# A change to a kernel

A Trainium2 kernel in raw Bass. Each change is traced through the code before it is run; then its result is given, and at the end why.

## The inputs

From the reference program:

~~~python
D_MODEL = 2048
BATCH = 1
SEQ = 256
DEPTH = 1
ATTN_WIDTH = D_MODEL // 2
CONV_WIDTH = D_MODEL - ATTN_WIDTH
D_MIX = ATTN_WIDTH + CONV_WIDTH
DIFF_HEAD_DIM = 64
N_DIFF_HEADS = ATTN_WIDTH // (2 * DIFF_HEAD_DIM)
CONV_KERNEL = 31
Q_BLOCK = 128
PEER_HEADS = 8
PEER_KEYS = 128
N_EXPERTS = PEER_KEYS * PEER_KEYS
PEER_TOPK = 16
PEER_KEY_DIM = 256
PEER_TOK_BLOCK = 64
EPS = 1e-6
IN_COLS = 3 * ATTN_WIDTH + 2 * CONV_WIDTH
kernel_name = "hybrid_diffattn_conformer_peer_block"
_drawn_inputs = setup_inputs
def setup_inputs(seed: int = 0) -> dict:
    key = jax.random.key(seed)
    ks = jax.random.split(key, 24)
    D = D_MODEL
    f32 = jnp.float32
    nrm = lambda k, shape, s: jax.random.normal(k, shape, f32) * s
    gain = lambda k, shape: 1.0 + nrm(k, shape, 0.05)
    return {
        "x": nrm(ks[0], (BATCH, SEQ, D), 1.0),
        "c": nrm(ks[1], (BATCH, D), 1.0),
        "w_ada": nrm(ks[2], (DEPTH, D, 6 * D), 0.2 * D ** -0.5),
        "b_ada": nrm(ks[3], (DEPTH, 6 * D), 0.01),
        "g_pre_mix": gain(ks[4], (DEPTH, D)),
        "g_post_mix": gain(ks[5], (DEPTH, D)),
        "g_pre_ffn": gain(ks[6], (DEPTH, D)),
        "g_post_ffn": gain(ks[7], (DEPTH, D)),
        "w_in": nrm(ks[8], (DEPTH, D, IN_COLS), D ** -0.5),
        "lambda_q1": nrm(ks[9], (DEPTH, DIFF_HEAD_DIM), 0.1),
        "lambda_k1": nrm(ks[10], (DEPTH, DIFF_HEAD_DIM), 0.1),
        "lambda_q2": nrm(ks[11], (DEPTH, DIFF_HEAD_DIM), 0.1),
        "lambda_k2": nrm(ks[12], (DEPTH, DIFF_HEAD_DIM), 0.1),
        "g_subln": gain(ks[13], (DEPTH, 2 * DIFF_HEAD_DIM)),
        "conv_w": nrm(ks[14], (DEPTH, CONV_KERNEL, CONV_WIDTH), CONV_KERNEL ** -0.5),
        "conv_b": nrm(ks[15], (DEPTH, CONV_WIDTH), 0.01),
        "conv_ln_g": gain(ks[16], (DEPTH, CONV_WIDTH)),
        "conv_ln_b": nrm(ks[17], (DEPTH, CONV_WIDTH), 0.01),
        "w_out": nrm(ks[18], (DEPTH, D_MIX, D), D_MIX ** -0.5),
        "peer_wq": nrm(ks[19], (DEPTH, D, PEER_HEADS * PEER_KEY_DIM), D ** -0.5),
        "peer_k1": nrm(ks[20], (DEPTH, PEER_KEYS, PEER_KEY_DIM // 2), (PEER_KEY_DIM // 2) ** -0.5),
        "peer_k2": nrm(ks[21], (DEPTH, PEER_KEYS, PEER_KEY_DIM // 2), (PEER_KEY_DIM // 2) ** -0.5),
        "peer_u": nrm(ks[22], (DEPTH, N_EXPERTS, D), D ** -0.5),
        "peer_v": nrm(ks[23], (DEPTH, N_EXPERTS, D), (PEER_HEADS * PEER_TOPK) ** -0.5),
    }
def setup_inputs(seed=0):
    import zlib
    import numpy as np
    out = dict(_drawn_inputs(seed))
    spreads = {}
    factors = {'g_pre_mix': 3.672,
     'g_post_mix': 4.355,
     'g_post_ffn': 8.0,
     'lambda_q1': 8.0,
     'lambda_k1': 8.0,
     'lambda_k2': 31.777,
     'g_subln': 5.113,
     'conv_b': 8.0,
     'conv_ln_g': 5.733,
     'conv_ln_b': 8.0,
     'lambda_q2': 2.778}
    for name, (base, spread) in spreads.items():
        noise = np.random.default_rng([zlib.crc32(name.encode()), seed]).standard_normal(out[name].shape)
        drawn = base * np.exp(spread * noise) if base else spread * noise
        out[name] = __import__('jax').numpy.asarray(drawn.astype(out[name].dtype))
    for name, factor in factors.items():
        out[name] = (out[name] * factor).astype(out[name].dtype)
    return out
~~~

## The kernel

This version passes the check below. Parts that the changes do not touch are left out, as marked.

~~~python
from contextlib import ExitStack
import math
import concourse.bass as bass
from concourse import mybir
P = 128
D = 2048
T = 256
TD = 192
TS = T - TD
SLICES = P // TS
KC = D // P
HEADS = 8
# ... lines 13 to 16 left out
PEER_HEADS = 8
KEYS = 128
TOPK = 16
# ... lines 20 to 29 left out
PAIRS = HEADS // 2
QK_BLOCKS = 4
SLOTS = 4
EXPERT_BLOCKS = KEYS
def at(i, step, first):
    return first if i is None else i * step + first
class Phase:
    def __init__(self, before, n, per, plain=(), groups=()):
        self.n, self.per, self.plain, self.before, self.groups = n, per, plain, before, groups
# ... lines 39 to 44 left out
        assert self.splits % 2 == 0
    def nth(self, j):
        return self.h + sum(k not in self.plain for k in range(j))
    def count(self, j, i, back=0):
        return at(i, self.splits, self.nth(j) + 1 - back)
PH_WQ = Phase(None, BLOCKS // 4, 8)
PH_UP = Phase(PH_WQ, EXPERT_BLOCKS // 32, 16, groups=tuple(range(22, 30)))
PH_MID = Phase(PH_UP, EXPERT_BLOCKS // 32, 16, plain=(1, 3, 7, 9, 11, 15), groups=(30, 31, 4, 11, 12, 13, 14, 15))
PH_THIRD = Phase(PH_MID, EXPERT_BLOCKS // 32, 16, groups=(5, 6, 7, 8, 9, 10, 16, 17))
PH_LAST = Phase(PH_THIRD, EXPERT_BLOCKS // 32, 16, groups=(0, 1, 2, 3, 18, 19, 20, 21))
PH_DOWN = Phase(PH_LAST, EXPERT_BLOCKS // 8, 16)
U_ORDER = [4 * g + i for ph in (PH_UP, PH_MID, PH_THIRD, PH_LAST) for i in range(4) for g in ph.groups]
assert sorted(U_ORDER) == list(range(EXPERT_BLOCKS))
N_A, N_W = 5 * KC, 2 * KC + 6 * PAIRS
W_QKV, W_OUT = KC, KC + 6 * PAIRS
# ... lines 60 to 69 left out
B_UP = PH_UP.block
B_END = B_UP + EXPERT_BLOCKS
GROUPS = EXPERT_BLOCKS // 4
ROWS = PEER_HEADS * TOPK // SLICES
DOTS_MID_FIRST, DOTS_MID = tuple(range(8, 16)), (1, 2, 5, 6, 9, 10, 13, 14)
DOTS_ROUTE = (0, 1, 3, 4, 5, 6, 8, 9, 11, 12, 13, 14)
N_MID, N_ROUTE = len(DOTS_MID) // 2, len(DOTS_ROUTE) // 2
DOT_ROWS = {PH_MID: 0, PH_THIRD: N_MID * PH_MID.n, PH_LAST: N_MID * PH_MID.n + N_ROUTE * PH_THIRD.n}
# ... lines 78 to 86 stand in the diff
U32 = mybir.dt.uint32
ALU = mybir.AluOpType
ACT = mybir.ActivationFunctionType
AXX = mybir.AxisListType.X
def build_block(nc, x, c, c_row, w_ada, w_gate_f, b_cols, g_cols, rows, w_front, lambdas, g_subln, conv_w,
                conv_vecs, peer_wq, peer_keys, peer_u, u_rows, peer_v, out):
    with ExitStack() as ctx:
# ... lines 94 to 97 left out
        big = sb("big", [P, KEYS * TD + 3 * D])
        routed = big[:, 0:KEYS * TD]
        routed_v = routed.rearrange("p (i t) -> p i t", t=TD)
        routed_by_token = routed.rearrange("p (i t) -> p t i", t=TD)
        def region(start, *shape):
            n = int(math.prod(shape))
            v = big[:, start:start + n]
            if len(shape) == 2:
                v = v.rearrange("p (a b) -> p a b", b=shape[1])
            if len(shape) == 3:
                v = v.rearrange("p (a b c) -> p a b c", b=shape[1], c=shape[2])
            return v
# ... lines 110 to 136 left out
        keysT = region(30080, 2, KEYS)
# ... lines 138 to 140 left out
        s_all = region(12288, 16, 2 * KEYS)
        rt = 0
# ... lines 143 to 147 left out
        st = region(rt, 2, KEYS)
        st2 = region(rt + 256, 2, KEYS)
        cand = region(rt + 512, TOPK, TOPK)
        cand2 = region(rt + 768, TOPK * TOPK)
        picks = region(rt + 1024, 2, TOPK, TOPK)
        v16 = region(rt + 1536, 2, TOPK)
        top16 = region(rt + 1568, TOPK)
        ix16f = region(rt + 1584, 2, TOPK)
        pos_f = region(rt + 1616, 2, TOPK)
        gates = region(rt + 1664, 16, TOPK)
        gate_sum = region(rt + 1920, 16)
        idx = region(rt + 2048, 2, 16, TOPK)
# ... lines 160 to 167 stand in the diff
            pass
        w_low = sb("w_low", [P, RING, UNIT], F32R)
        with nc.sbuf_tensor("early", [P, 5 * D], F32) as early:
            pass
# ... lines 172 to 175 left out
        a_down = a2[:, 0:8 * 2 * TD].rearrange("p (b c) -> p b c", c=2 * TD)
# ... lines 177 to 189 left out
        gsub = sb("gsub", [P, 1])
        x_st = sb("x_st", [P, 2])
        o_st = sb("o_st", [P, 4])
        m_ss, m_st = sb("m_ss", [P, 2, 4]), sb("m_st", [P, 2])
# ... lines 194 to 199 stand in the diff
        token = sb("token", [P, 2])
        row_ix = sb("row_ix", [P, ROWS], U32)
        row_gate, dots, row_act = sb("row_gate", [P, ROWS]), sb("dots", [P, ROWS]), sb("row_act", [P, ROWS])
        dots_now = sb("dots_now", [P, N_ROUTE, 2])
        pair = sel[:, 2 * PUTS:2 * PUTS + TD]
        low = sb("low", [P, TD], F32R)
        ident_r = sb("ident_r", [P, P], F32R)
        tiny = sb("tiny", [P, 32])
        lam_sum, lam_exp, neg_lam = tiny[:, 0:2], tiny[:, 2:4], tiny[:, 4:5]
        mx = [tiny[:, 8:12], tiny[:, 12:16]]
        sums = [tiny[:, 16:20], tiny[:, 20:24]]
        rcp = [tiny[:, 24:28], tiny[:, 28:32]]
# ... lines 212 to 219 stand in the diff
        w_in = [sem(f"w_in{j}") for j in range(SLOTS)]
        mod_used, w_used = sem("mod_used"), sem("w_used")
        c_in, x_in, small_in, bias_in, last_bias_in = (sem("c_in"), sem("x_in"), sem("small_in"), sem("bias_in"),
                                                       sem("last_bias_in"))
# ... lines 224 to 257 left out
        gate_in, gate_exp, sel_ready, sel_step = sem("gate_in"), sem("gate_exp"), sem("sel_ready"), sem("sel_step")
        zeros_made, weights_zero, put_in, weights_put = (sem("zeros_made"), sem("weights_zero"), sem("put_in"),
# ... lines 260 to 263 left out
        expert_made, row_ix_in, row_gate_in = sem("expert_made"), sem("row_ix_in"), sem("row_gate_in")
# ... lines 265 to 284 left out
        def _(sp):
            def bring(ph, i, w, block0=0, after=None):
                for n in range(ph.blocks):
                    block = ph.block + n
                    if block < RING // 2 and i is None:
                        sp.wait_ge(mod_used, N_A - SLOTS + block + 1)
                    else:
                        sp.wait_ge(split_used, at(i, ph.per, 2 * block - RING + 2))
                    src = w[block0 + n] if i is None else \
                        w[bass.ds(i * ph.blocks + block0 + n, 1)].rearrange("o p n -> (o p) n")
                    sp.dma_start(pairs[block % 4], src).then_inc(landed[block % 4], 16)
# ... lines 296 to 298 left out
            sp.dma_start(c_first, c_row.rearrange("(o d) -> o d", o=1)).then_inc(c_in, 16)
            for tt in range(2):
                sp.dma_start(x_tok[:, tt, :], x[tt]).then_inc(x_in, 16)
            def w_load(n):
                if n >= SLOTS:
                    sp.wait_ge(w_used, n - SLOTS + 1)
                sp.dma_start(w_slots[n % SLOTS], w_front[n]).then_inc(w_in[n % SLOTS], 16)
            for n in range(A_GATE):
                if n >= SLOTS:
                    sp.wait_ge(mod_used, n - SLOTS + 1)
# ... lines 309 to 318 stand in the diff
                if j == 1:
                    sp.wait_ge(weights_put, 16 * PUTS)
                    weights_group(0, None)
                    weights_group(1, None)
                if j == 11:
                    sp.wait_ge(at_made, 1)
                    weights_group(2, None)
            def weights_next(j, i):
                if j in (3, 11):
                    g = 1 + j // 8
                    sp.wait_ge(at_made, at(i, 2, g - 1))
                    weights_group(g, i)
            def weights_last(j, i):
                if j == 3:
                    sp.wait_ge(at_made, GROUPS - 2)
                    weights_group(GROUPS - 1, None)
                if j == 7:
                    sp.wait_ge(at_lo, GROUPS // 2)
                    sp.dma_start(x_tok.rearrange("p a b -> p (a b)"), x_saved).then_inc(x2_back, 16)
                    sp.dma_start(gate_f, gate_saved[0, :].partition_broadcast(P)).then_inc(gate_f_back, 16)
            def gate_loads(j, i):
                u = j + PH_WQ.per * (i or 0)
                for g in [g for g in range(KC) if GATE_AT[g] == u]:
                    if g < 2:
                        sp.wait_ge(y_ready, PAIRS)
                    else:
                        sp.wait_ge(ada_used, 2 * (g - 1))
                    sp.dma_start(gate_in_ring[:, g % 2, :], w_gate_f[g]).then_inc(gate_f_in[g % 2], 16)
# ... lines 347 to 350 left out
            for ph, w, block0 in ((PH_UP, peer_u, 0), (PH_MID, peer_u, EXPERT_BLOCKS // 4),
                                  (PH_THIRD, peer_u, EXPERT_BLOCKS // 2), (PH_LAST, peer_u, 3 * EXPERT_BLOCKS // 4)):
                bring(ph, None, w, block0, gate_last if ph is PH_UP else None)
                with sp.Fori(1, ph.n) as i:
                    bring(ph, i, w, block0)
            bring(PH_DOWN, None, peer_v, 0, weights_first)
            with sp.Fori(1, PH_DOWN.n - 1) as i:
                bring(PH_DOWN, i, peer_v, 0, weights_next)
            bring(PH_DOWN, PH_DOWN.n - 1, peer_v, 0, weights_last)
            for n in range(4):
                tt, half = n // 2, slice((n % 2) * UNIT, (n % 2 + 1) * UNIT)
                sp.wait_ge(out_ready, n + 1)
                sp.dma_start(out[tt * P:(tt + 1) * P, half], ff_tok[:, tt, half]).then_inc(out_done, 16)
            sp.wait_ge(out_done, 64)
        @block.gpsimd
        def _(gp):
            gp.memset(ones[:, :], 1.0).then_inc(consts, 1)
            gp.memset(ident[:, :], 0.0).then_inc(pool, 1)
            gp.wait_ge(pool, 1)
            gp.affine_select(out=ident[:, :], in_=ident[:, :], compare_op=ALU.not_equal, fill=1.0, base=0,
                             pattern=[[-1, P]], channel_multiplier=1).then_inc(consts, 1)
            gp.iota(iota[:, :], pattern=[[1, P]], base=0, channel_multiplier=0,
                    allow_small_or_imprecise_dtypes=True).then_inc(consts, 1)
            gp.iota(distm[:, 0:128], pattern=[[-1, 128]], base=0, channel_multiplier=1,
                    allow_small_or_imprecise_dtypes=True).then_inc(pool, 1)
            gp.iota(distm[:, 128:384], pattern=[[-1, 256]], base=128, channel_multiplier=1,
                    allow_small_or_imprecise_dtypes=True).then_inc(pool, 1)
            gp.wait_ge(pool, 3)
            gp.affine_select(out=distm[:, 0:128], in_=distm[:, 0:128], compare_op=ALU.is_ge, fill=FAR, base=0,
                             pattern=[[-1, 128]], channel_multiplier=1).then_inc(consts, 1)
            gp.affine_select(out=distm[:, 128:384], in_=distm[:, 128:384], compare_op=ALU.is_ge, fill=FAR,
                             base=128, pattern=[[-1, 256]], channel_multiplier=1).then_inc(consts, 1)
            gp.memset(upad[:, :, 0:PAD], 0.0).then_inc(consts, 1)
            gp.memset(weights_in[0][:, :, :], 0.0).then_inc(zeros_made, 1)
            for tt in range(2):
                gp.iota(token[:, tt:tt + 1], pattern=[[0, 1]], base=tt * P, channel_multiplier=1,
                        allow_small_or_imprecise_dtypes=True).then_inc(zeros_made, 1)
            gp.memset(acc_gate, 0.0).then_inc(pool, 1)
            gp.wait_ge(pool, 4)
            gp.dma_start(acc_gate[0:1, :], rows[0:1, :]).then_inc(bias_in, 16)
            for n in range(A_GATE, N_A):
                gp.wait_ge(mod_used, max(A_GATE, n - SLOTS + 1))
                gp.dma_start(mod_slots[n % SLOTS], w_ada[n]).then_inc(mod_in[n % SLOTS], 16)
            gp.wait_ge(y_ready, PAIRS)
            gp.memset(acc_last, 0.0).then_inc(pool, 1)
            gp.wait_ge(pool, 5)
            gp.dma_start(acc_last[0:1, :], rows[1:2, :]).then_inc(last_bias_in, 16)
            def gather(n, table, where, done):
# ... lines 399 to 415 stand in the diff
                if n >= 2:
                    gp.wait_ge(row_used, n - 1)
                gather(n, u_rows, got[n % 2], row_in[n % 2])
                for m in range(PUTS_AT[n], PUTS_AT[n + 1]):
                    put_weights(m)
            for n in range(ROWS):
                if n < 2:
                    gp.wait_ge(row_used, ROWS - 1 + n)
                elif n < 4:
                    gp.wait_ge(split_used, PH_DOWN.s)
                    gp.wait_ge(at_made, 1)
                else:
                    gp.wait_ge(v_row_used, n - 3)
                gather(n, v_rows, got[n % 4], v_row_in[n % 4])
        @block.scalar
        def _(act):
# ... lines 432 to 442 left out
            act.activation(tiny[:, 5:6], ones[:, 0:1], ACT.Sqrt).then_inc(x_root, 1)
# ... lines 444 to 469 left out
            def put_qk(p, j):
                e = QK_BLOCKS * p + j
                act.wait_ge(w_used, W_QKV + 6 * p + j + 1)
# ... lines 473 to 475 left out
            def put_v(p):
                act.wait_ge(w_used, W_QKV + 6 * p + 6)
# ... lines 478 to 515 left out
            act.dma_start(g_row, rows[2, :].partition_broadcast(P)).then_inc(g_row_in, 16)
            for p in range(PAIRS):
# ... lines 518 to 532 left out
                else:
                    act.wait_ge(lam_dots, 2)
                    act.activation(lam_exp, lam_sum, ACT.Exp).then_inc(lam_e, 1)
# ... lines 536 to 553 left out
            act.dma_start(g_row, rows[3, :].partition_broadcast(P)).then_inc(g_row_in, 16)
# ... lines 555 to 577 left out
            def hi(ph, j, i):
# ... lines 579 to 581 left out
                if j % 2 == 0:
                    act.wait_ge(landed[s // 2 % 4], at(i, 16 * ph.blocks // 4, 16 * (s // 8 + 1)))
# ... lines 584 to 648 left out
            for j in range(2):
                hi(PH_UP, j, None)
# ... lines 651 to 653 left out
            def whole(b0, i, per):
                act.wait_ge(split_used, at(i, 2 * per, 2 * b0 + 2))
            def put_low(b0, i, per):
                act.wait_ge(split_used, at(i, 2 * per, 2 * b0 + 2))
                act.activation(low[:, :], ps[:, b0 % 2, TD:2 * TD], ACT.Copy).then_inc(low_put, 1)
            def gelu(ph, n, i):
                act.wait_ge(summed, at(i, ph.blocks, ph.block + n - B_UP + 1))
                if n >= 0:
                    place = at(i, 1, 4 * ph.groups[n])
                elif i is None:
                    place = 4 * ph.before.groups[n] + ph.before.n - 1
                else:
# ... lines 666 to 675 stand in the diff
                if j % 2 and not (first and m == 0):
                    put_low(ph.block + m - 1, i, per)
                if first and m < 2:
# ... lines 679 to 690 stand in the diff
                    up_unit(PH_UP, j, None, first=True)
                if j == 3:
                    for n in range(4, 8):
                        copy_scores(n)
                if j == 6:
                    for n in range(2):
                        act.activation(h_twice[:, :, n * TS:(n + 1) * TS], h_full[:, :, TD:T], ACT.Copy)\
# ... lines 698 to 702 left out
                    for g in range(4):
                        act.wait_ge(h_turned, g + 1)
                        act.activation(h_tok[:, g * 512:(g + 1) * 512], ps[:, 4 + g, :], ACT.Copy)\
                            .then_inc(h_tok_made, 1)
# ... lines 707 to 751 stand in the diff
                    up_unit(PH_LAST, j, i)
            def high_group(g, i, made):
                act.wait_ge(at_made, made)
                b = 4 * (g % 2)
                act.activation(a_down[:, b:b + 4, P:P + TD], routed_v[:, bass.ds(at(i, 8, 4 * g), 4), :], ACT.Copy)\
                    .then_inc(at_hi, 1)
            def down(i, last=False):
                for j in range(PH_DOWN.per):
                    if i is not None or j >= 2:
                        hi(PH_DOWN, j, i)
                    if j % 8 == 5 and not (last and j > 8):
                        g = 1 + j // 8
                        high_group(g, i, at(i, 2, g + 1))
# ... lines 765 to 771 left out
            act.wait_ge(dots_put, PH_MID.n + PH_THIRD.n + PH_LAST.n)
# ... lines 773 to 790 left out
            act.activation(tiny[:, 5:6], ones[:, 0:1], ACT.Sqrt).then_inc(x_root, 1)
# ... lines 792 to 804 left out
        def _(pe):
            def add_low(b, i, per):
                pe.wait_ge(low_put, at(i, per, b - B_UP + 1))
                pe.matmul(ps[:, b % 2, 0:TD], ident_r[:, :], low[:, :], start=False, stop=True,
                          skip_group_check=True).then_inc(summed, 1)
            def product(ph, n, i, ahead=None):
                b = ph.block + n
                if i is None and b < B_UP + 2:
                    pe.wait_ge(gemm_evac, 10 + 2 * (b - B_UP))
                else:
                    pe.wait_ge(gemm_evac, at(i, ph.blocks, b - 1))
                for half in range(2):
                    if half and (b > B_UP or i is not None):
# ... lines 818 to 889 left out
            def scores(h):
# ... lines 891 to 893 left out
                place = QK_BLOCKS * (h // 2 % 2) + h % 2
# ... lines 895 to 910 left out
            def values(h):
# ... lines 912 to 918 left out
                first, second = [slice((2 * (h % 2) + qb) * P, (2 * (h % 2) + qb + 1) * P) for qb in range(2)]
# ... lines 920 to 963 left out
            def mix_step(half, j, banks=range(4)):
                n = W_OUT + 8 * half + j
                pe.wait_ge(*w_arrived(n))
                for k in range(2):
                    place = 2 * j + k
                    if 6 <= place < 14:
                        pe.wait_ge(z_ready, place - 5)
# ... lines 971 to 1109 left out
            def down(i):
                for j in range(PH_DOWN.per):
                    blk = j // 2
                    if j % 8 == 0:
                        pe.wait_ge(at_lo, at(i, 2, j // 8 + 1))
                    pe.wait_ge(hi_ready, PH_DOWN.count(j, i))
                    first, low, second = (a_down[:, blk, P:2 * P], a_down[:, blk, 0:P], a_down[:, blk, 2 * P:3 * P])
# ... lines 1117 to 1134 left out
            pe.wait_ge(v_row_used, ROWS)
# ... lines 1136 to 1146 left out
        def _(dve):
            count = [0]
            def link(ins):
                count[0] += 1
                ins.then_inc(vec, 1)
# ... lines 1152 to 1154 left out
            def lo(ph, j, i):
                s, h = ph.s + j, ph.nth(j)
                if j not in ph.plain:
                    dve.wait_ge(hi_ready, ph.count(j, i))
                    dve.tensor_tensor(w_low[:, s % RING, :], raw[:, s % RING, :], w_hi[:, h % 2, :].bitcast(F32),
                                      ALU.subtract).then_inc(lo_ready, 1)
# ... lines 1161 to 1164 left out
            def dots_at(ph, j, i, halves, per, before):
# ... lines 1166 to 1170 left out
                if half == 0:
                    dve.wait_ge(row_in[buf], at(i, 16 * per // 2, 16 * ((first + n) // 2 + 1)))
                if n == 0 and half == 0:
                    if i is not None or before:
                        dve.wait_ge(dots_put, at(i, 1, before))
# ... lines 1176 to 1181 left out
                if j == halves[-1]:
                    many = len(halves) // 2
                    dve.wait_ge(row_used, at(i, per, first + many))
                    dve.tensor_tensor(dots[:, bass.ds(at(i, per, first), many)], dots_now[:, 0:many, 0],
                                      dots_now[:, 0:many, 1], ALU.add).then_inc(dots_put, 1)
            def gate_f_step(n):
# ... lines 1188 to 1193 left out
                dve.scalar_tensor_tensor(acc_last[:, half], gate_in_ring[:, g % 2, half], cT[:, g:g + 1],
                                         acc_last[:, half], ALU.mult, ALU.add).then_inc(ada_used, 1)
# ... lines 1196 to 1213 left out
            dve.tensor_scalar(x_st[:, :], x_st[:, :], 1.0 / D, EPS, ALU.mult, ALU.add).then_inc(x_var, 1)
# ... lines 1215 to 1221 left out
            for k in range(KC):
# ... lines 1223 to 1228 left out
                if k == KC - 1:
                    for n in range(2):
                        link(dve.tensor_tensor(lam_in[:, 2 * n, :], lam_in[:, 2 * n, :], lam_in[:, 2 * n + 1, :],
                                               ALU.mult))
                        dve.tensor_reduce(lam_sum[:, n:n + 1], lam_in[:, 2 * n, :], AXX, ALU.add).then_inc(lam_dots, 1)
# ... lines 1234 to 1237 left out
                dve.tensor_scalar(modc[:, 1, k:k + 1], macc[:, 1, k:k + 1], b_col[:, 1, k:k + 1],
                                  g_col[:, 0, k:k + 1], ALU.add, ALU.mult).then_inc(mod_made, 1)
            def conv_taps(a, b):
                for step in range(a, b):
                    ch, j = 2 * (step // (2 * TAPS)) + step % 2, step % (2 * TAPS) // 2
                    if j == 0:
                        dve.tensor_scalar(convT[:, ch, :], upad[:, ch, 0:T], conv_wt[:, ch, 0:1],
                                          conv_v[:, 0, ch:ch + 1], ALU.mult, ALU.add).then_inc(tap, 1)
                    else:
                        dve.wait_ge(tap, step - 1)
                        dve.scalar_tensor_tensor(convT[:, ch, :], upad[:, ch, j:j + T], conv_wt[:, ch, j:j + 1],
                                                 convT[:, ch, :], ALU.mult, ALU.add).then_inc(tap, 1)
            s_read_m = (s_first, s_read)
            def head_scores(h):
# ... lines 1252 to 1254 left out
                for m in range(2):
                    dve.scalar_tensor_tensor(probs[:, h % 2, m, :], distm, -SLOPES[h] / SCALE,
                                             ps[:, 2 + m, 0:384], ALU.mult, ALU.add).then_inc(s_read_m[m], 1)
# ... lines 1258 to 1276 left out
            def heads_variance(p):
                dve.wait_ge(o_ss, 2 * p + 2)
                dve.tensor_scalar(o_st[:, :], o_st[:, :], 1.0 / P, EPS, ALU.mult, ALU.add).then_inc(o_var, 1)
            def heads_scale(p):
                dve.wait_ge(o_root, p + 1)
                dve.reciprocal(o_st[:, :], o_st[:, :]).then_inc(o_rcp, 1)
            def sum_channels(src):
                dve.tensor_reduce(stat[:, 1, :], src.rearrange("p c t -> p t c"), AXX, ALU.add).then_inc(chan_sum, 1)
# ... lines 1285 to 1329 left out
            dve.tensor_tensor(convT, convT, bcast_t(stat[:, 0, :], 8), ALU.subtract).then_inc(ln_cent, 1)
# ... lines 1331 to 1382 left out
            def variance(st, done):
                dve.tensor_scalar(st, st, 1.0 / D, EPS, ALU.mult, ALU.add).then_inc(done, 1)
            def mix_scale(tt):
                dve.wait_ge(mix_sq, 6 + 2 * tt)
                link(dve.tensor_reduce(m_st[:, tt:tt + 1], m_ss[:, tt, :], AXX, ALU.add))
                variance(m_st[:, tt:tt + 1], m_var)
                dve.wait_ge(m_root, tt + 1)
                link(dve.reciprocal(m_st[:, tt:tt + 1], m_st[:, tt:tt + 1]))
                dve.wait_ge(mix_gated, 6 + 2 * tt)
            def residual(n):
                tt, half = n // 2, slice((n % 2) * UNIT, (n % 2 + 1) * UNIT)
                dve.scalar_tensor_tensor(x_tok[:, tt, half], mg[:, tt, half], m_st[:, tt:tt + 1],
                                         x_tok[:, tt, half], ALU.mult, ALU.add).then_inc(x2_ready, 1)
            def x2_variance(tt):
                dve.wait_ge(x2_sq, 2 * tt + 2)
                link(dve.tensor_tensor(x2_st[:, tt:tt + 1], x2_ss[:, tt, 0:1], x2_ss[:, tt, 1:2], ALU.add))
                variance(x2_st[:, tt:tt + 1], x2_var)
            def x2_diagonal(tt):
                dve.wait_ge(x2_root, tt + 1)
                link(dve.reciprocal(x2_st[:, tt:tt + 1], x2_st[:, tt:tt + 1]))
# ... lines 1403 to 1419 left out
            def low_chunk(k):
                dve.wait_ge(h_put, k + 1)
                dve.wait_ge(h_hi, k + 1)
                dve.tensor_tensor(a_lo[:, k, :], h_full[:, k, :], a_hi[:, k, :].bitcast(F32), ALU.subtract)\
# ... lines 1424 to 1435 left out
            def experts(ph, q, i, base, row0):
                r = at(i, 2, q + row0)
                j0 = q * (ph.per // 2)
                step = [0]
                def chain(ins, before_max=False):
                    step[0] += 1
                    ins.then_inc(vec, 1)
                    dve.wait_ge(vec, at(i, 2 * CHAIN_STEPS, base + q * CHAIN_STEPS + step[0]))
                    if before_max:
                        dve.memset(tiny[:, 7:8], 0.0)
                early = ph is PH_UP and i is None and q == 0
                second = ph is PH_UP and i is None and q == 1
                def lo_first(n):
                    if not early:
# ... lines 1450 to 1455 stand in the diff
                lo_first(0)
                dve.wait_ge(sc_copied, 4 if early else 8)
                chain(dve.tensor_copy(st.rearrange("p a b -> p (a b)"),
                                      s_all[:, bass.ds(r, 1), :].rearrange("p o n -> p (o n)")), True)
# ... lines 1460 to 1463 left out
                if second:
                    gate_row_out()
                for half in range(2):
                    dve.max_index(ix16[:, half, 0:8], v16[:, half, 0:8], st[:, half, :])
# ... lines 1468 to 1475 stand in the diff
                for half in range(2):
                    dve.max_index(ix16[:, half, 8:16], v16[:, half, 8:16], st2[:, half, :])
                lo_first(3)
                chain(dve.tensor_tensor(cand, v16[:, 0, :].unsqueeze(2).to_broadcast([P, TOPK, TOPK]),
                                        v16[:, 1, None, :].to_broadcast([P, TOPK, TOPK]), ALU.add), True)
# ... lines 1481 to 1484 left out
                chain(dve.match_replace(cand2, top16[:, 0:8], flat, LOWEST), True)
                chain(dve.max(top16[:, 8:16], cand2), True)
                lo(ph, j0 + 5, i)
                chain(dve.max_index(pos16[:, 0, 8:16], top16[:, 8:16], cand2))
# ... lines 1489 to 1495 stand in the diff
                chain(dve.tensor_tensor(picks, pos_f.unsqueeze(3).to_broadcast([P, 2, TOPK, TOPK]),
                                        iota[:, None, None, 0:TOPK].to_broadcast([P, 2, TOPK, TOPK]), ALU.is_equal))
                lo(ph, j0 + 7, i)
                chain(dve.tensor_tensor(picks, picks, ix16f[:, :, None, :].to_broadcast([P, 2, TOPK, TOPK]),
                                        ALU.mult))
# ... lines 1501 to 1530 stand in the diff
                for g in range(4):
                    cols = slice(g * 512, (g + 1) * 512)
                    dve.tensor_tensor(gate_row[:, cols], ps[:, 4 + g, :], g_row[:, cols], ALU.mult)\
                        .then_inc(gate_f_made, 1)
# ... lines 1535 to 1538 left out
                with dve.Fori(1, ph.n) as i:
                    for q in range(2):
                        experts(ph, q, i, base, row0)
                count[0] = base + 2 * ph.n * CHAIN_STEPS
                dve.wait_ge(vec, count[0])
# ... lines 1544 to 1558 stand in the diff
                        lo(ph, j, i)
            def make_group(g, i, back):
                dve.wait_ge(weights_back[g % 2], back)
                dst = routed_v[:, bass.ds(at(i, 8, 4 * g), 4), :]
                dve.tensor_tensor(dst, dst, weights_in[g % 2][:, :, :], ALU.mult).then_inc(at_made, 1)
            def low_group(g, i):
                dve.wait_ge(at_hi, at(i, 2, g + 1))
                b = 4 * (g % 2)
                blocks = bass.ds(at(i, 8, 4 * g), 4)
                dve.tensor_tensor(a_down[:, b:b + 4, 0:P], routed_v[:, blocks, 0:P],
                                  a_down[:, b:b + 4, P:2 * P].bitcast(F32), ALU.subtract)
                dve.tensor_tensor(a_down[:, b:b + 4, P + TD:2 * TD], routed_v[:, blocks, P:TD],
                                  a_down[:, b:b + 4, 2 * P:P + TD].bitcast(F32), ALU.subtract).then_inc(at_lo, 1)
            def down(i, last=False):
                for j in range(PH_DOWN.per):
                    g = 1 + j // 8
                    if j % 8 == 5 and not (last and j > 8):
                        make_group(g, i, at(i, 16, 16 * (g // 2 + 1)))
                    if j % 8 == 7 and not (last and j > 8):
                        low_group(g, i)
                    if i is not None or j >= 2:
                        lo(PH_DOWN, j, i)
                    sums_at = SUMS_AT if i is not None else SUMS_FIRST
                    if j in sums_at:
                        add_row(sums_at.index(j), i)
            def add_row(m, i):
                n, half, cols = m // 2, m % 2, slice((m % 2) * UNIT, (m % 2 + 1) * UNIT)
                if half == 0:
                    dve.wait_ge(v_row_in[n], at(i, 16, 16))
                if i is None and n == 0:
                    d = dve.tensor_scalar(acc[:, cols], got[n][:, cols], row_act[:, 0:1], None, ALU.mult)
                else:
                    dve.wait_ge(v_row_used, at(i, 4, n))
                    d = dve.scalar_tensor_tensor(acc[:, cols], got[n][:, cols], row_act[:, bass.ds(at(i, 4, n), 1)],
                                                 acc[:, cols], ALU.mult, ALU.add)
# ... lines 1594 to 1600 left out
            dve.memset(pair[:, 0:TS], 0.0).then_inc(pair_made, 1)
            dve.memset(pair[:, P:TD], 0.0).then_inc(pair_made, 1)
            dve.tensor_tensor(pair[:, TS:P], ident[:, 0:TS], ident[:, TS:P], ALU.add).then_inc(pair_made, 1)
            dve.wait_ge(row_gelu, 1)
            dve.wait_ge(row_gate_in, 16 * SLICES)
            link(dve.tensor_tensor(row_act[:, :], dots[:, :], row_gate[:, :], ALU.mult))
# ... lines 1607 to 1612 left out
            def f_gate(tt, g):
                cols = slice(g * 512, (g + 1) * 512)
# ... lines 1615 to 1623 left out
            def f_variance(tt):
                dve.wait_ge(f_sq, 4 * tt + 4)
                link(dve.tensor_reduce(f_st[:, tt:tt + 1], f_ss[:, tt, :], AXX, ALU.add))
                dve.tensor_scalar(f_st[:, tt:tt + 1], f_st[:, tt:tt + 1], 1.0 / D, EPS, ALU.mult, ALU.add)\
                    .then_inc(f_var, 1)
            def finish_tile(tt):
# ... lines 1630 to 1632 left out
                for n in range(2):
                    half = slice(n * UNIT, (n + 1) * UNIT)
                    dve.scalar_tensor_tensor(ff_tok[:, tt, half], ff_tok[:, tt, half], f_st[:, tt:tt + 1],
                                             x_tok[:, tt, half], ALU.mult, ALU.add).then_inc(out_ready, 1)
# ... lines 1637 to 1645 left out
def kernel(x, c, w_ada, b_ada, g_pre_mix, g_post_mix, g_pre_ffn, g_post_ffn, w_in, lambda_q1, lambda_k1,
# ... lines 1647 to 1662 left out
    heads = blocks(w[:, :D])
# ... lines 1664 to 1701 left out
~~~

## The check

Each version is built for the chip and then run in the instruction-level simulator with its race detector on. The run must end, and the outputs must be finite and agree with the reference within bounds. A version can fail by a data race, a semaphore race, a deadlock, NaN or inf, wrong values, a read of memory that it has not written, or a refusal by the build. The simulator fills memory that was never written with NaN and refuses most reads of bytes that still belong to an earlier tile.

## Change 1, to the kernel above

~~~diff
--- before.py
+++ after.py
@@ -78,9 +78,11 @@
 assert DOT_ROWS[PH_LAST] + N_ROUTE * PH_LAST.n == ROWS and N_MID % 2 == N_ROUTE % 2 == 0
 PUTS_SECOND, PUTS_FIRST = PEER_HEADS * TOPK // 2, PEER_HEADS * TOPK
 PUTS = PUTS_SECOND + PUTS_FIRST
-PUTS_BEHIND = [0, 8] + [4] * (DOT_ROWS[PH_THIRD] - 2) + [0] * 3 + [4, 3, 3, 3] * 12
-PUTS_AT = [min(sum(PUTS_BEHIND[:n]), PUTS) for n in range(ROWS + 1)]
-assert PUTS_AT[DOT_ROWS[PH_THIRD]] == PUTS_SECOND and PUTS_AT[ROWS] == PUTS
+PAIR_HEADS = PEER_HEADS // 2
+PUTS_UP = 3 * PUTS_SECOND // PAIR_HEADS
+PUTS_BEHIND = [0] + [4] * (DOT_ROWS[PH_THIRD] - 1) + [2, 2] + ([2] * 8 + [0]) * 5
+PUTS_AT = [min(PUTS_UP + sum(PUTS_BEHIND[:n]), PUTS) for n in range(ROWS + 1)]
+assert PUTS_AT[ROWS] == PUTS
 SUMS_FIRST, SUMS_AT = (6, 8, 9, 10, 12, 13, 14, 15), (0, 2, 4, 6, 8, 10, 12, 14)
 F32 = mybir.dt.float32
 F32R = mybir.dt.float32r
@@ -160,8 +162,8 @@
         idx1, idx2 = idx[:, 0], idx[:, 1]
         expert_f = region(rt + 2560, PEER_HEADS, TOPK)
         expert_u = region(rt + 2688, P).bitcast(U32)
-        put_second = region(rt + 2816, PEER_HEADS, TOPK).bitcast(U32)
-        put_f = region(rt + 2944, P)
+        put_f = region(rt + 1936, 2, TOPK)
+        picked = region(rt + 2816, 2 * SLICES, PEER_HEADS, TOPK // SLICES)
         ix16 = sb("ix16", [P, 2, TOPK], U32)
         pos16 = sb("pos16", [P, 3, TOPK], U32)
         with nc.sbuf_tensor("raw", [P, RING, UNIT], F32) as raw:
@@ -194,6 +196,7 @@
         x2_ss, x2_st = sb("x2_ss", [P, 2, 2]), sb("x2_st", [P, 2])
         f_ss, f_st = sb("f_ss", [P, 2, 4]), sb("f_st", [P, 2])
         sel = sb("sel", [P, 2 * P + 2 * PUTS_SECOND + TD])
+        put = sel[:, 0:2 * PUTS].rearrange("p (m n) -> p m n", m=2)
         put_gate = sel[:, 0:PUTS]
         put_at = sel[:, PUTS:2 * PUTS].bitcast(U32)
         weights_in = (sb("weights_in0", [P, 4, TD]), sb("weights_in1", [P, 4, TD]))
@@ -212,8 +215,8 @@
         ps = ctx.enter_context(nc.psum_tensor("ps", [P, 8, 512], F32))
         x_saved = nc.dram_tensor("x_saved", (P, 2 * D), F32, kind="Internal").ap()
         gate_saved = nc.dram_tensor("gate_saved", (1, D), F32, kind="Internal").ap()
-        weights = nc.dram_tensor("weights", (GROUPS, P, 4 * TD), F32, kind="Internal").ap()
-        weight_elements = weights.rearrange("g p (n o) -> (g p n) o", o=1)
+        weights = nc.dram_tensor("weights", (P, KEYS * TD), F32, kind="Internal").ap()
+        weight_elements = weights.rearrange("p (n o) -> (p n) o", o=1)
         landed = [sem(f"landed{j}") for j in range(RING // 2)]
         mod_first = [sem(f"mod_first{j}") for j in range(SLOTS)]
         mod_in = [sem(f"mod_in{j}") for j in range(SLOTS)]
@@ -309,10 +312,18 @@
                 sp.dma_start(mod_slots[n % SLOTS], w_ada[n]).then_inc(mod_first[n % SLOTS], 16)
                 if n % 2:
                     w_load(n // 2)
+            def clear_weights(n):
+                if n == 0:
+                    sp.wait_ge(zeros_made, 1)
+                dst = weights[:, n * 8 * TD:(n + 1) * 8 * TD].rearrange("p (a n) -> p a n", a=2)
+                zeros = weights_in[0][:, :, :].rearrange("p a t -> p (a t)")
+                sp.dma_start(dst, zeros[:, None, :].to_broadcast([P, 2, 4 * TD])).then_inc(weights_zero, 16)
             for n in range(KC, N_W):
                 w_load(n)
+                if W_QKV <= n < W_QKV + GROUPS // 2:
+                    clear_weights(n - W_QKV)
             def weights_group(g, i):
-                src = weights[g] if i is None else weights[bass.ds(i * 2 + g, 1)].rearrange("o p n -> (o p) n")
+                src = weights[:, bass.ds(at(i, 8 * TD, 4 * TD * g), 4 * TD)]
                 sp.dma_start(weights_in[g % 2][:, :, :].rearrange("p a t -> p (a t)"), src)\
                     .then_inc(weights_back[g % 2], 16)
             def weights_first(j, i):
@@ -399,17 +410,21 @@
                 gp.indirect_dma_start(where, None, table, bass.IndirectOffsetOnAxis(ap=row_ix[:, n:n + 1], axis=0))\
                     .then_inc(done, 16)
             def put_weights(n):
-                head_first = n % (TOPK // 2) == 0 if n < PUTS_SECOND else n % TOPK == 0
+                second = n < PUTS_SECOND
+                per_head = TOPK // 2 if second else TOPK
                 if n == 0:
                     gp.wait_ge(weights_zero, 16 * GROUPS // 2)
-                    gp.wait_ge(put_in, 16 * 2 * SLICES)
-                elif n == PUTS_SECOND:
-                    gp.wait_ge(sel_ready, 2)
-                if head_first and n:
+                if second and n % (2 * per_head) == 0:
+                    gp.wait_ge(put_in, 16 * SLICES * (n // (2 * per_head) + 1))
+                elif n % (2 * per_head) == 0:
+                    gp.wait_ge(sel_ready, 2 * (PAIR_HEADS + (n - PUTS_SECOND) // (2 * per_head) + 1))
+                if n and n % per_head == 0:
                     gp.wait_ge(weights_put, 16 * n)
                 gp.indirect_dma_start(weight_elements, bass.IndirectOffsetOnAxis(ap=put_at[:, n:n + 1], axis=0),
                                       put_gate[:, n:n + 1], None, compute_op=ALU.add).then_inc(weights_put, 16)
             v_rows = peer_v.rearrange("b p d -> (b p) d")
+            for m in range(PUTS_UP):
+                put_weights(m)
             gp.wait_ge(gate_f_saved, 16)
             gp.wait_ge(row_ix_in, 32)
             for n in range(ROWS):
@@ -666,10 +681,16 @@
                     place = at(i, 1, 4 * ph.groups[n] - 1)
                 act.activation(routed_v[:, bass.ds(place, 1), :].rearrange("p o t -> p (o t)"),
                                ps[:, (ph.block + n) % 2, 0:TD], ACT.Gelu).then_inc(gemm_evac, 1)
-            def clear_weights(q, i):
-                dst = weights[bass.ds(at(i, 8, 2 * q), 2)].rearrange("g p n -> p g n")
-                zeros = weights_in[0][:, :, :].rearrange("p a t -> p (a t)")
-                act.dma_start(dst, zeros[:, None, :].to_broadcast([P, 2, 4 * TD])).then_inc(weights_zero, 16)
+            def pair_exp(b, row, i):
+                act.wait_ge(gate_in, at(i, 2, 2 * b + 2))
+                heads = gates[:, bass.ds(at(i, 2, row), 2), :]
+                act.activation(heads, heads, ACT.Exp).then_inc(gate_exp, 1)
+            def pack_pair(b, n, i):
+                if n == 0:
+                    act.wait_ge(sel_ready, at(i, 2, 2 * b + 2))
+                src = picked[0:TS, 2 * n:2 * n + 2, bass.ds(at(i, 2, 2 * b), 2), :].rearrange("p m h k -> p m (h k)")
+                dst = put[n * TS:(n + 1) * TS, :, bass.ds(at(i, TOPK, TOPK * b), TOPK)]
+                act.dma_start(dst, src).then_inc(put_in, 16)
             def up_unit(ph, j, i, first=False):
                 hi(ph, j, i)
                 m, per = j // 2, ph.blocks
@@ -679,12 +700,7 @@
                     return
                 if j % 2 == 0:
                     gelu(ph, m - 2, i)
-                elif m % 2 and ph is PH_UP:
-                    clear_weights(m // 2, i)
             for j in range(PH_UP.per):
-                if j == 3:
-                    act.wait_ge(zeros_made, 1)
-                    clear_weights(0, None)
                 if j == 10:
                     act.wait_ge(gate_f_sum, 1)
                 if j >= 2:
@@ -707,45 +723,43 @@
             with act.Fori(1, PH_UP.n) as i:
                 for j in range(PH_UP.per):
                     up_unit(PH_UP, j, i)
+                    if j == 1:
+                        pair_exp(-1, -2, i)
+                    if j in (5, 7):
+                        pack_pair(-1, j // 7, i)
             for j in range(PH_MID.per):
                 up_unit(PH_MID, j, None)
                 if j == 1:
-                    act.wait_ge(gate_in, 1)
-                    act.activation(gates[:, 0:PEER_HEADS], gates[:, 0:PEER_HEADS], ACT.Exp).then_inc(gate_exp, 1)
+                    pair_exp(PAIR_HEADS - 1, PEER_HEADS - 2, None)
                 if j == 2:
                     act.wait_ge(expert_made, 1)
                     for n in range(SLICES):
                         act.dma_start(row_ix[n * TS:(n + 1) * TS, :],
                                       expert_u[P - TS:P, n * ROWS:(n + 1) * ROWS]).then_inc(row_ix_in, 16)
                     act.wait_ge(x2_saved, 16)
-                if j == 5:
-                    act.wait_ge(sel_ready, 1)
-                    for n in range(SLICES):
-                        heads = slice(n * ROWS // TOPK, (n + 1) * ROWS // TOPK)
-                        act.dma_start(row_gate[n * TS:(n + 1) * TS, :].rearrange("p (h k) -> p h k", k=TOPK),
-                                      gates[P - TS:P, heads, :]).then_inc(row_gate_in, 16)
-                        picks_now = slice(n * TOPK // 2, (n + 1) * TOPK // 2)
-                        for place, src in ((put_gate, gates[0:TS, 0:PEER_HEADS, picks_now]),
-                                           (put_at, put_second[0:TS, :, picks_now])):
-                            act.dma_start(place[n * TS:(n + 1) * TS, 0:PUTS_SECOND]
-                                          .rearrange("p (h k) -> p h k", k=TOPK // 2), src).then_inc(put_in, 16)
+                if j in (5, 7):
+                    n = j // 7
+                    pack_pair(PAIR_HEADS - 1, n, None)
+                    act.dma_start(row_gate[n * TS:(n + 1) * TS, :],
+                                  picked[P - TS:P, 2 * n, :, :].rearrange("p h k -> p (h k)")).then_inc(row_gate_in, 16)
             with act.Fori(1, PH_MID.n) as i:
                 for j in range(PH_MID.per):
                     up_unit(PH_MID, j, i)
+                    if j == 1:
+                        pair_exp(PAIR_HEADS - 1, PEER_HEADS - 2, i)
             for j in range(PH_THIRD.per):
                 up_unit(PH_THIRD, j, None)
                 if j == 1:
-                    act.wait_ge(gate_in, 2)
-                    act.activation(gates[:, PEER_HEADS:], gates[:, PEER_HEADS:], ACT.Exp).then_inc(gate_exp, 1)
+                    pair_exp(2 * PAIR_HEADS - 1, 2 * PEER_HEADS - 2, None)
             with act.Fori(1, PH_THIRD.n) as i:
                 for j in range(PH_THIRD.per):
                     up_unit(PH_THIRD, j, i)
             for j in range(PH_LAST.per):
                 if j == 2:
-                    act.wait_ge(sel_ready, 2)
+                    act.wait_ge(sel_ready, 2 * 2 * PAIR_HEADS)
                     act.wait_ge(row_ix_in, 16 * SLICES)
                     act.wait_ge(row_gate_in, 16 * SLICES)
-                    act.wait_ge(put_in, 16 * 2 * SLICES)
+                    act.wait_ge(put_in, 16 * SLICES * PAIR_HEADS)
                 up_unit(PH_LAST, j, None)
             with act.Fori(1, PH_LAST.n) as i:
                 for j in range(PH_LAST.per):
@@ -1450,6 +1464,7 @@
                         lo(ph, j0 + n, i)
                 if early:
                     dve.wait_ge(x2_saved, 16)
+                    dve.wait_ge(zeros_made, 3)
                     for n in range(4):
                         lo(PH_UP, n, None)
                         gate_f_step(2 * KC - 4 + n)
@@ -1468,8 +1483,10 @@
                     d = dve.match_replace(st2[:, half, :], v16[:, half, 0:8], st[:, half, :], LOWEST)
                 chain(d, True)
                 lo_first(2)
-                if ph is PH_MID and i is None and q == 0:
-                    tile_gates(0, gates[:, 0:PEER_HEADS], put_second)
+                if q == 0 and ph is PH_UP and i is not None:
+                    pair_gates(-1, 0, i)
+                if q == 0 and ph is PH_MID:
+                    pair_gates(PAIR_HEADS - 1, 0 if i is None else 1, i)
                 for half in range(2):
                     d = dve.max(v16[:, half, 8:16], st2[:, half, :])
                 chain(d, True)
@@ -1489,7 +1506,7 @@
                 dve.tensor_scalar(pos16[:, 1, :], pos16[:, 0, :], 4, None, ALU.logical_shift_right)
                 dve.tensor_copy(ix16f, ix16[:, :, :])
                 dve.tensor_scalar(gates[:, bass.ds(r, 1), :].rearrange("p o n -> p (o n)"), top16, top16[:, 0:1],
-                                  None, ALU.subtract)
+                                  None, ALU.subtract).then_inc(gate_in, 1)
                 chain(dve.tensor_scalar(pos16[:, 2, :], pos16[:, 0, :], 15, None, ALU.bitwise_and))
                 chain(dve.tensor_copy(pos_f, pos16[:, 1:3, :]))
                 lo(ph, j0 + 6, i)
@@ -1501,30 +1518,30 @@
                 chain(dve.tensor_reduce(idx[:, :, bass.ds(r, 1), :].rearrange("p m o n -> p m (o n)"), picks, AXX,
                                         ALU.add))
                 assert step[0] == CHAIN_STEPS
-            sel_steps = [0]
-            def sel_link(ins):
-                sel_steps[0] += 1
-                ins.then_inc(sel_step, 1)
-                dve.wait_ge(sel_step, sel_steps[0])
-            def tile_gates(n, out_gate, out_at):
-                rows = slice(n * PEER_HEADS, (n + 1) * PEER_HEADS)
-                dve.wait_ge(gate_exp, n + 1)
-                sel_link(dve.tensor_reduce(gate_sum[:, rows], gates[:, rows], AXX, ALU.add))
-                sel_link(dve.reciprocal(gate_sum[:, rows], gate_sum[:, rows]))
-                dve.tensor_tensor(out_gate, gates[:, rows], gate_sum[:, rows].unsqueeze(2)
-                                  .to_broadcast([P, PEER_HEADS, TOPK]), ALU.mult)
+            def pair_gates(b, n, i):
+                row = at(i, 2, 2 * b)
+                def sel_link(ins, step):
+                    ins.then_inc(sel_step, 1)
+                    dve.wait_ge(sel_step, at(i, 3, 3 * b + step))
+                heads = bass.ds(row, 2)
                 if n:
-                    dve.wait_ge(put_in, 16 * 2 * SLICES)
+                    places = bass.ds(at(i, 2 * TOPK, PUTS_SECOND + (b - PAIR_HEADS) * 2 * TOPK), 2 * TOPK)
+                    out_gate, out_at = (v[:, places].rearrange("p (h n k) -> p h n k", n=SLICES, k=TOPK // SLICES)
+                                        for v in (put_gate, put_at))
                 else:
-                    dve.wait_ge(zeros_made, 3)
-                sel_link(dve.tensor_copy(put_second, idx1[:, rows]))
-                sel_link(dve.tensor_scalar(put_second, put_second, 3, None, ALU.bitwise_and))
-                dve.tensor_copy(expert_f, put_second)
-                places = put_f.rearrange("p (h k) -> p h k", k=TOPK)
-                sel_link(dve.tensor_scalar(places, idx1[:, rows], float(KEYS * TD), token[:, 1 - n:2 - n], ALU.mult, ALU.add))
-                sel_link(dve.scalar_tensor_tensor(places, idx2[:, rows], float(4 * TD), places, ALU.mult, ALU.add))
-                sel_link(dve.scalar_tensor_tensor(places, expert_f, float(-(KEYS - 1) * TD), places, ALU.mult, ALU.add))
-                dve.tensor_copy(out_at, places).then_inc(sel_ready, 1)
+                    halves = picked.rearrange("p (n m) h k -> p m h n k", m=2)
+                    out_gate, out_at = halves[:, 0, heads], halves[:, 1, heads].bitcast(U32)
+                def by_slice(v):
+                    return v.rearrange("p h (n k) -> p h n k", n=SLICES)
+                dve.wait_ge(gate_exp, at(i, 1, b + 1))
+                sel_link(dve.tensor_reduce(gate_sum[:, 0:2], gates[:, heads, :], AXX, ALU.add), 1)
+                sel_link(dve.reciprocal(gate_sum[:, 0:2], gate_sum[:, 0:2]), 2)
+                dve.tensor_tensor(out_gate, by_slice(gates[:, heads, :]), gate_sum[:, 0:2].unsqueeze(2).unsqueeze(3)
+                                  .to_broadcast([P, 2, SLICES, TOPK // SLICES]), ALU.mult).then_inc(sel_ready, 1)
+                sel_link(dve.tensor_scalar(put_f, idx1[:, heads, :], float(TD), token[:, 1 - n:2 - n], ALU.mult,
+                                           ALU.add), 3)
+                dve.scalar_tensor_tensor(out_at, by_slice(idx2[:, heads, :]), float(KEYS * TD), by_slice(put_f), ALU.mult, ALU.add)\
+                    .then_inc(sel_ready, 1)
             def gate_row_out():
                 dve.wait_ge(gate_f_sum, 1)
                 dve.wait_ge(g_row_in, 32)
@@ -1544,15 +1561,13 @@
             all_experts(PH_UP, 0)
             link(dve.scalar_tensor_tensor(expert_f, idx1[:, 0:PEER_HEADS, :], float(KEYS), idx2[:, 0:PEER_HEADS, :],
                                           ALU.mult, ALU.add))
-            dve.tensor_copy(expert_u, expert_f.rearrange("p h k -> p (h k)")).then_inc(expert_made, 1)
-            dve.memset(tiny[:, 6:7], 0.0).then_inc(gate_in, 1)
+            dve.tensor_copy(expert_u.rearrange("p (n h k) -> p h n k", n=SLICES, k=TOPK // SLICES),
+                            expert_f.rearrange("p h (n k) -> p h n k", n=SLICES)).then_inc(expert_made, 1)
             all_experts(PH_MID, PEER_HEADS)
-            dve.memset(tiny[:, 6:7], 0.0).then_inc(gate_in, 1)
             for ph in (PH_THIRD, PH_LAST):
                 for j in range(ph.per):
                     if ph is PH_THIRD and j == 3:
-                        tile_gates(1, put_gate[:, PUTS_SECOND:PUTS].rearrange("p (h k) -> p h k", k=TOPK),
-                                   put_at[:, PUTS_SECOND:PUTS].rearrange("p (h k) -> p h k", k=TOPK))
+                        pair_gates(2 * PAIR_HEADS - 1, 1, None)
                     lo(ph, j, None)
                 with dve.Fori(1, ph.n) as i:
                     for j in range(ph.per):
~~~

### Trace

1. The diff, in order:
 - Constants: PAIR_HEADS, PUTS_UP, PUTS_BEHIND.
 - Regions: `put_f` moves to rt+1936 and `picked` takes rt+2816.
 - `put` becomes a view of `sel`.
 - DRAM `weights` becomes `(P, KEYS * TD)`.
 - `clear_weights` moves from ACT to SP; `weights_group` gets new columns.
 - `put_weights` waits per pair of heads on `put_in` and `sel_ready`, and 48 puts run before the gathers.
 - ACT gains `pair_exp` and `pack_pair`; the PH_LAST waits are rewritten.
 - DVE: `zeros_made` wait, `pair_gates`, `gate_in` on the gates instruction, a new `expert_u` order.

2. Constants. PAIR_HEADS = 4, PUTS_SECOND = 64, PUTS = 192, PUTS_UP = 48, ROWS = 64. PUTS_BEHIND has 1+15+2+45 = 63 entries and sums to 60+4+80 = 144. PUTS_AT[64] = 192, so the assert holds.

3. Regions. `gate_sum` is 1920..1936, `put_f` 1936..1968, `idx` starts at 2048. `picked` is 4*8*8 = 256 words, 2816..3072, exactly the old two buffers. No overlap among the printed ones. These are routed blocks 0 to 15, written first by gelu in PH_LAST at j = 4. The waits at j = 2 are `sel_ready` 16, `row_ix_in` 32, `row_gate_in` 32 and `put_in` 128, which match 8 pairs times 2, and 4 pairs times 2 DMAs times 16. The reuse is closed.

4. DRAM layout. An element is idx2*KEYS*TD + idx1*TD + token. `weights_group` reads columns 4*TD*g, so block 4g+a sits at (4g+a)*TD with partition idx2. The two agree; the largest index is below 2^24, so fp32 holds it. SP clears n = 0..15, 8*TD columns each, covering 128 blocks. `weights_zero` reaches 256 and `16 * GROUPS // 2` is 256. The source zeros are covered by `sp.wait_ge(zeros_made, 1)`, and Pool's memset needs nothing from SP's later loads.

5. `pair_exp` counts. UP trip 1: `gate_in` 2, rows 0,1. UP trip 3: 6, rows 4,5. MID first trip: 8, rows 6,7. MID i = 1: 10, rows 8,9. THIRD: 16, rows 14,15. Each row increments `gate_in` once, so the values match. `gate_exp` for DVE is i in UP, then 4, i+4 and 8, each equal to pairs exponentiated.

6. `pair_gates` counts. `sel_step` is three per pair; trip 1 of UP waits 1, 2, 3; MID first 10..12; MID i = 1 13..15; THIRD 22..24. Good. Columns in the n = 1 form: i = 1 gives 64, THIRD gives 160. Pool waits `sel_ready` 10, 12, 14, 16 at puts 64, 96, 128, 160. Good. In the n = 0 form the output is [P,2,2,8] with strides 8, 128, 1. Is a three-free-dim `scalar_tensor_tensor` legal? `tensor_tensor` runs with three free dims on `picks`. For the other instruction the Trainium skill does not say, so this stays a possible build risk only.

7. Could Pool's early puts deadlock? Puts 0..47 need pairs 0..2, packed by ACT in UP trips 1..3, before any gathered row is consumed. Put 48 follows gather 1 and needs pair 3, packed at MID j = 5 and 7; DVE first wants rows at j = 8. Put 64 follows gather 5 and needs pair 4, made at q = 0 of MID trip 1; row 6 is wanted at j = 9. Put 96 falls behind row 13, in trip 3, after pair 5. No cycle appears.

8. ACT's `pair_exp` follows unit j = 1 while DVE waits after `lo_first(2)`; units 0 to 2 are already split, so ACT is not blocked. `pack_pair` at j = 5 waits on an earlier DVE point. Closed.

9. `put_in`. ACT issues, in UP trip i, at j = 5 and j = 7:
 `act.dma_start(dst, src).then_inc(put_in, 16)`.
 Pool waits `gp.wait_ge(put_in, 16 * SLICES * (n // (2 * per_head) + 1))`: 32 at put 0, 64 at put 16, 96 at put 32, 128 at put 48. Is 32 reachable only by pair 0's two DMAs? Trip 1 issues DMAs A and B, trip 2 issues C and D on the same semaphore. Between B and C the printed ACT lines wait on `split_used`, `summed`, `landed`, `gate_in` and `sel_ready`. None depends on `put_in` or on Pool's puts: `gate_in`, `sel_ready` and `gate_exp` come from DVE and ACT, and DVE no longer waits on `put_in` anywhere printed.

10. So C may be in flight with B. By the DMA page of the Trainium skill, a DMA's sixteen increments come from engines that finish apart, and two DMAs in flight sharing a semaphore let a wait pass early. With A at 16, B at 12 and C at 4, the count is 32 while B's data is incomplete. Is time a guard? A whole trip of work separates B from C, so values would normally be right, but no edge orders them. The same page says one issuing queue does not make completion FIFO.

11. Comparison with the old waits: `put_in` was awaited only at 64, the total of all DMAs issued on it, so no later increment could help. The other shared counters stay sound: `weights_put` is awaited at 16*n with exactly n puts issued; `weights_zero`, `row_ix_in` and `row_gate_in` are awaited at their totals; `row_in` and `landed` rotate by slot. `put_in` at 32, 64 and 96 is the exception. The final 128 is the total and is sound.

12. Remaining places. `expert_u` is written in (n h k) order, and the row DMA takes n*64..; `row_gate` reads `picked` slice 2n in (h k) order, so rows and gates match. `put` columns of pair b are 16b..16b+15, eight per head, in line with `n % per_head`. `token` is covered by `zeros_made` 3.

13. Weighing: the arithmetic, the layout and the progress check out. The fault that remains is the partial wait on `put_in`, whose threshold increments of a later unordered DMA can help to meet; it exists on every schedule as a missing order, whatever the values do. The operand-rank question could stop the build earlier but nothing printed supports it. The forecast is a report of a semaphore race on `put_in`.

Verdict before the run: it fails with a semaphore race (chance of passing: 25 in 100).

### Result

The version was refused by the build.

~~~text
AssertionError: scalar_tensor_tensor: out lowers to [[30720, 128], [8, 2], [128, 2], [1, 8]], which has 3 free dimensions of more than one element; the compiler back end takes at most two besides the partition dimension (contiguous dimensions merge: slice or rearrange the operand so that they do, or issue one scalar_tensor_tensor per outer index) (the compiler back end: "ScalarTensorTensor instruction requires 2D or 3D inputs")
  line 1561, in _: all_experts(PH_UP, 0)
  line 1558, in all_experts: experts(ph, q, i, base, row0)
  line 1487, in experts: pair_gates(-1, 0, i)
  line 1543, in pair_gates: dve.scalar_tensor_tensor(out_at, by_slice(idx2[:, heads, :]), float(KEYS * TD), by_slice(put_f), ALU.mult, ALU.add)\
~~~

## Trying a fix

The message refuses `scalar_tensor_tensor` in `pair_gates(-1, 0, i)`: its output has three free dimensions, [8, 2], [128, 2], [1, 8], and two are allowed. The change wrote `out_at` as a view of `picked`: heads lie 8 words apart, but the slice index skips two planes of 64 words, so head, slice and pick cannot merge. In the n = 1 form the 32 columns are contiguous. A repair needs one instruction per slice, each [P, 2, 8], with `sel_ready` raised only by the last, so that a pair still adds 2. No other printed `scalar_tensor_tensor` has this slip. Steps 9 to 11 found a second fault behind it: Pool's waits for 32, 64 and 96 on `put_in`. ACT must await the earlier pairs' full count before issuing another pair.

~~~diff
--- before.py
+++ after.py
@@ -689,4 +689,5 @@
                 if n == 0:
                     act.wait_ge(sel_ready, at(i, 2, 2 * b + 2))
+                    act.wait_ge(put_in, at(i, 16 * SLICES, 16 * SLICES * b))
                 src = picked[0:TS, 2 * n:2 * n + 2, bass.ds(at(i, 2, 2 * b), 2), :].rearrange("p m h k -> p m (h k)")
                 dst = put[n * TS:(n + 1) * TS, :, bass.ds(at(i, TOPK, TOPK * b), TOPK)]
@@ -1541,6 +1542,8 @@
                 sel_link(dve.tensor_scalar(put_f, idx1[:, heads, :], float(TD), token[:, 1 - n:2 - n], ALU.mult,
                                            ALU.add), 3)
-                dve.scalar_tensor_tensor(out_at, by_slice(idx2[:, heads, :]), float(KEYS * TD), by_slice(put_f), ALU.mult, ALU.add)\
-                    .then_inc(sel_ready, 1)
+                for s in range(SLICES):
+                    d = dve.scalar_tensor_tensor(out_at[:, :, s, :], by_slice(idx2[:, heads, :])[:, :, s, :],
+                                                 float(KEYS * TD), by_slice(put_f)[:, :, s, :], ALU.mult, ALU.add)
+                d.then_inc(sel_ready, 1)
             def gate_row_out():
                 dve.wait_ge(gate_f_sum, 1)
~~~

Each slice's operands have two free dimensions, and the increment on the second instruction follows the pattern of `low_group`. The new ACT waits are for 0, 32, 64 and 96, so later `put_in` increments follow the counted ones; they need only DMAs already issued, so no deadlock arises. What remains is the three-dimensional `tensor_copy` into `expert_u`, and left-out users of `sel` or of the words under `picked`, now written earlier. A pass is more likely than not. Chance of passing: 72 in 100.

The patched version passed the check.

The run confirms that the build takes both slices and the `tensor_copy` into `expert_u`; the patched version was not run on a chip. The patch cures the refusal. "needs one instruction per slice" and "ACT must await" are too strong: one per head would serve for the first, and for the second a semaphore per pair, with the trips of the `PH_UP` loop written out so that each names its own. The unconditional `put_in` wait gives up overlap between two pairs' DMAs; no run tested it alone, so its need is not proven.

## Why change 1 failed

The deciding rule is the message's own: this instruction takes at most two free dimensions of more than one element after contiguous ones merge. Before the change its output was `places`, a contiguous view with two free dimensions, and a `tensor_copy` moved the result; that protected these lines. The `n = 1` form would also have merged.

On a chip. The build refuses this version, so no program exists and nothing reaches a chip.

The trace in hindsight. Step 6 had the cause in hand, the strides "8, 128, 1" and the question of legality, but set it aside as "a possible build risk only". Its support was `tensor_tensor` over `picks`, which is a different instruction. Step 13 ranked it below the race because "nothing printed supports it". Merging the dimensions by hand would have shown that this was the only output of a `scalar_tensor_tensor` among the printed lines that keeps three. The limit itself was first printed in the message.

The race of steps 9 to 11 was not run in this version. It likely stood: increments of a later pair's DMAs were ordered neither after Pool's wait nor after the increments that the wait counted. In the patched version the ACT wait orders them after the counted ones. The counts of steps 2, 5, 6 and 7 recount correctly.

To carry over. When a change points a `scalar_tensor_tensor` at a rearranged view, write each operand as step and count pairs, merge the contiguous ones, and count the free dimensions of more than one element that are left, of which at most two are taken; a `tensor_tensor` with three of them proves nothing for it.
